# A change to a kernel

A Trainium2 kernel in raw Bass. Each change is traced through the code before it is run; then its result is given, and at the end why.

## The inputs

From the reference program:

~~~python
D_MODEL = 1024
BATCH = 1
SEQ = 1024
DEPTH = 2
HEAD_DIM = 64
BLOCK_Q = 128
NEG_INF = -1e30
RMS_EPS = 1e-6
MLA_HEADS = 8
MLA_NOPE_DIM = 64
MLA_ROPE_DIM = 32
MLA_V_DIM = 64
MLA_Q_RANK = 256
MLA_KV_RANK = 128
ROPE_THETA = 10000.0
FOX_HEADS = 8
DIL_GROUPS = ((128, 1), (512, 4), (2048, 16))
DIL_HEADS = 4
DIL_WIDTH = 3 * DIL_HEADS * HEAD_DIM
NSA_HEADS = 4
NSA_CMP_LEN = 32
NSA_CMP_STRIDE = 16
NSA_CMP_HIDDEN = 256
NSA_SEL_BLOCK = 64
NSA_TOPK = 16
NSA_WINDOW = 512
NSA_FORCE_SCORE = 1e9
T5_BUCKETS = 32
T5_MAX_DIST = 2048
T5_HEADS = 3 * DIL_HEADS + NSA_HEADS
D_FF = 4 * D_MODEL
PLE_DIM = 256
EVEN_IN_SIZES = (MLA_Q_RANK, MLA_KV_RANK, MLA_ROPE_DIM,
                 FOX_HEADS * HEAD_DIM, FOX_HEADS * HEAD_DIM, FOX_HEADS * HEAD_DIM, FOX_HEADS)
EVEN_IN_WIDTH = MLA_Q_RANK + MLA_KV_RANK + MLA_ROPE_DIM + 3 * FOX_HEADS * HEAD_DIM + FOX_HEADS
EVEN_OUT_WIDTH = MLA_HEADS * MLA_V_DIM + FOX_HEADS * HEAD_DIM
N_EVEN = (DEPTH + 1) // 2
~~~

The reference program's inputs, by name, type and shape:

~~~text
x: float32 [1, 1024, 1024]
p: float32 [2, 1, 1024, 256]
positions: int32 [1, 1024]
t5_bias: float32 [32, 16]
ev_w_in: float32 [1, 1024, 1960]
ev_q_norm: float32 [1, 256]
ev_w_uq: float32 [1, 256, 768]
ev_kv_norm: float32 [1, 128]
ev_w_ukv: float32 [1, 128, 1024]
ev_forget_bias: float32 [1, 8]
ev_w_out: float32 [1, 1024, 1024]
od_w_in: float32 [1, 1024, 2956]
od_cmp_pos_k: float32 [1, 32, 64]
od_cmp_pos_v: float32 [1, 32, 64]
od_cmp_w1_k: float32 [1, 2048, 256]
od_cmp_w2_k: float32 [1, 256, 64]
od_cmp_w1_v: float32 [1, 2048, 256]
od_cmp_w2_v: float32 [1, 256, 64]
od_w_out: float32 [1, 512, 1024]
norm_mix_pre: float32 [2, 1024]
norm_mix_post: float32 [2, 1024]
norm_mlp_pre: float32 [2, 1024]
norm_mlp_post: float32 [2, 1024]
w_mlp_up: float32 [2, 1024, 4096]
w_mlp_down: float32 [2, 4096, 1024]
ple_norm: float32 [2, 1024]
w_ple_gate: float32 [2, 1024, 1024]
w_ple_proj: float32 [2, 256, 1024]
~~~

## The kernel

This version passes the check below. Parts that the changes do not touch are left out, as marked.

~~~python
import math
from contextlib import ExitStack
import numpy as np
import concourse.bass as bass
from concourse import mybir
F32 = mybir.dt.float32
F32R = mybir.dt.float32r
I32 = mybir.dt.int32
ALU = mybir.AluOpType
ACT = mybir.ActivationFunctionType
P = 128
S = 1024
D = 1024
DC = D // P
NB = S // P
HALF = 512
HD = 64
# ... lines 18 to 29 left out
def unit_plan():
    full = lambda kind, idx, step=0, src="x": (8, src, [(kind, idx, step)])
    mlp = [full("up", c) for c in range(HID_GROUP)]
    mlp += [(4, "hid", [("down", 2 * j, 0), ("down", 2 * j + 1, 0)]) for j in range(DC // 2)]
    segs = []
    def rest(l):
# ... lines 36 to 38 left out
        segs.append((f"ple{l}", 1, [(2, "p", [("ple", 4 * a + j, 0) for j in range(4)]) for a in range(2)]))
        segs.append((f"gate{l}", 1, [full("gate", c) for c in range(DC)]))
    segs.append(("in0a", 1, [full("cq", 0), full("cq", 1), full("cq", 2), full("misc", 0)]))
    segs.append(("in0p", 1, [full("foxs", 0), full("foxs", 1)]))
    segs.append(("in0d", 1, [full("foxs", 2), full("foxs", 3)]))
    segs.append(("in0b", 2, [full("foxs", 4, 2), full("foxs", 5, 2)]))
    segs.append(("in0c", 2, [full("fox", 0, 2), full("fox", 1, 2)]))
    segs.append(("up0", 1, [(2, "cq", [(("uqn", "uqr")[j % 2], 2 * a + j // 2, 0) for j in range(4)]) for a in range(2)]
# ... lines 47 to 57 stand in the diff
    return segs
EXTRA = {"in0a": [("brow", 0), ("brow", 1), ("brow", 2)], "in1c": [("gt", 0)]}
# ... lines 60 to 66 stand in the diff
DVE_ALL = 17
ACT_RELEASES = {"gt", "uqn", "ukv", "out", "ple", "brow"}
DVE_RELEASES = {"cq", "misc", "fox", "foxs", "odd", "odds", "oddk", "dil", "up", "down", "gate", "uqr", "ukw"}
SPLIT = {"foxs", "odds", "oddk"}
STORED = {"fox", "odd"} | SPLIT
class Tile:
    def __init__(self, kind, idx, no, prev):
        self.kind, self.idx, self.no = kind, idx, no
# ... lines 75 to 84 left out
        if kind in STORED:
# ... lines 86 to 90 left out
        self.no, self.k, self.src, self.tiles, self.tiles_end = no, k, src, tiles, tiles_end
class Seg:
    def __init__(self, name, n, iters):
        self.name, self.n, self.iters = name, n, iters
def build_segments(extra_before):
    segs, extras, tiles, units = {}, {}, [], []
# ... lines 97 to 101 left out
        iters = []
# ... lines 103 to 110 left out
        segs[name] = Seg(name, n, iters)
# ... lines 112 to 134 left out
DILATED = ("d1", "d4", "d16")
NSA = ("cmp", "sel", "win")
SMALL = DILATED + ("cmp",)
TURN_LAG, VALUE_LAG = 2, 5
# ... lines 139 to 146 left out
    if kind in ("fox", "mla", "sel"):
# ... lines 148 to 161 left out
        self.no, self.job, self.e, self.i = no, job, e, i
        self.kind = job.kind
        self.blocks = blocks_of(job.kind, i)
# ... lines 165 to 170 left out
        self.no, self.job, self.e, self.c, self.tasks, self.buf = no, job, e, c, tasks, no % 2
        self.k0 = min(t.blocks[0] for t in tasks)
# ... lines 173 to 178 left out
        self.no, self.job, self.e, self.h, self.tasks, self.chunks = no, job, e, h, tasks, chunks
class Job:
    def __init__(self, no, kind, pair):
        self.no, self.kind, self.pair, self.slot = no, kind, pair, no % 2
        self.chunk = {"fox": 4 + pair, "mla": pair}.get(kind, pair if kind in DILATED else 2 + pair)
        self.tasks, self.chunks, self.halves, self.vgroups = [], [], [], []
class Phase:
    pass
def build_attention():
    jobs, tasks, chunks, halves = [], [], [], []
# ... lines 189 to 191 left out
        ph = Phase()
        ph.name, ph.jobs, ph.tasks = name, [], []
        for kind, pair in plan:
# ... lines 195 to 244 left out
    for t in tasks:
        last = tasks[t.no - 1].kind if t.no else t.kind
        if (t.kind in SMALL) != (last in SMALL):
            run0 = t.no
        if (t.kind in SMALL, t.kind in DILATED) != (last in SMALL, last in DILATED):
# ... lines 250 to 267 left out
    for ph in phases.values():
        ts = ph.tasks
        ph.steps = []
        get = lambda k: ts[k] if 0 <= k < len(ts) else None
        merging = []
        for s in range(len(ts) + VALUE_LAG + 2 + MERGE_PIECES + 2 * NB):
            st = Phase()
            st.logits, st.turn, st.values, st.norm, st.out, st.start = get(s), get(s - TURN_LAG), None, None, None, None
            if st.logits and st.logits.first_of_head and st.logits.e == 0:
                st.start = st.logits.job
            ended = get(s - VALUE_LAG)
            if ended and ended is ended.chunk.tasks[1]:
                st.values = ended.chunk
                if ended.chunk.closes:
                    st.norm = ended.chunk.half
            st.out = ph.steps[-1].norm if ph.steps else None
            st.merge = [(j, s - s0) for j, s0 in merging if 0 < s - s0 <= MERGE_PIECES]
# ... lines 285 to 290 stand in the diff
                    for k in range(DC):
                        if 5 * m + UNIT_STEPS[k] == i:
                            (st.early if k == DC - 1 else st.late).append((3 * n + m, k))
                            if k == DC - 1:
                                st.ended = 3 * n + m
            if st.logits and st.logits.i in SPLIT_STEPS:
                here, e = st.logits.job, st.logits.e
                target = here if e == 0 else ph.jobs[ph.jobs.index(here) + 1] if here is not ph.jobs[-1] else None
# ... lines 299 to 313 left out
    for ph in phases.values():
        end = Phase()
        end.tasks, end.chunks = ph.tasks[-1].no + 1, ph.jobs[-1].chunks[-1].no + 1
# ... lines 317 to 319 left out
        last = ph.jobs[-1].halves[-1]
        end.xl, end.fin, end.cor, end.whole = last.xl, last.fin, last.cor, last.whole
        ph.end = end
    return phases, groups
def wait(eng, sem, value):
    if value > 0:
        eng.wait_ge(sem, value)
def program(nc, ins, out):
    segs, extras, tiles, units = build_segments(EXTRA)
    phases, pt_groups = build_attention()
    ctx = ExitStack()
    with ctx:
        nc_base = 16512 // 32 * 32
        def sb(name, shape, kb, dt=F32):
            return nc.alloc_sbuf_tensor_at(name, shape, dt, offset=nc_base + int(kb * KB))
        def sem(name):
            return ctx.enter_context(nc.semaphore(name))
        H = sb("H", [P, DC, S], 0)
        XH = sb("XH", [P, DC, S], 32, F32R)
        XL = sb("XL", [P, DC, S], 64, F32R)
# ... lines 340 to 344 left out
        T = sb("T", [P, 2, S], 160)
        HALVES = sb("HALVES", [P, 2, 2, S], 160, F32R)
        TL, QR = HALVES[:, 0], HALVES[:, 1]
        Q = sb("Q", [P, 2, S], 168)
        R = sb("R", [P, S], 176)
        RAW = sb("RAW", [P, 2, S], 180)
        WH = sb("WH", [P, 2, S], 188, F32R)
# ... lines 352 to 368 left out
        X1L = sb("X1L", [P, DC, S], 96, F32R)
# ... lines 370 to 373 left out
        SPREAD = [sb("SPREAD0", [P, HALF], 178), sb("SPREAD1", [P, HALF], 46)]
        RQ = sb("RQ", [P, S], 28)
        RK = sb("RK", [P, S], 76)
# ... lines 377 to 383 stand in the diff
        PF = sb("PF", [P, 2, 3, 256], 72)
        CORR = sb("CORR", [P, HALF], 176)
        O = sb("O", [P, S], 92)
        DU = [sb("DU0", [P, 3, S], 160), sb("DU1", [P, 3, S], 48)]
# ... lines 388 to 393 left out
        CMPMASK = sb("CMPMASK", [P, NB * HD], 92)
# ... lines 395 to 398 left out
        HIDU = sb("HIDU", [P, 2, 2, HD], 51)
        W2K = sb("W2K", [P, 2, P], 52)
# ... lines 401 to 407 stand in the diff
        IDENT = sb("IDENT", [P, P], o)
        ONES = sb("ONES", [P, P], o + 0.5)
        IDR = sb("IDR", [P, P], o + 1, F32R)
        MKR = sb("MKR", [P, P], o + 1.5, F32R)
        GAINS = sb("GAINS", [P, 10, DC], o + 2)
# ... lines 413 to 418 left out
        KCH = sb("KCH", [P, HD], o + 3, F32R)
        KCL = sb("KCL", [P, HD], o + 3.25, F32R)
# ... lines 421 to 423 left out
        ACC = ps("ACC", [P, 2, S])
        TR = ps("TR", [P, 2, HALF])
        OP = ps("OP", [P, 2, HALF])
# ... lines 427 to 454 left out
        s_evD = sem("s_evD")
# ... lines 456 to 463 left out
        s_sq = sem("s_sq")
# ... lines 465 to 470 left out
        s_xh = sem("s_xh")
        s_x = sem("s_x")
# ... lines 473 to 489 left out
        s_qk = sem("s_qk")
# ... lines 491 to 502 left out
        s_ox = sem("s_ox")
        s_pm = sem("s_pm")
# ... lines 505 to 508 left out
        s_hsp = sem("s_hsp")
        s_hre = sem("s_hre")
        s_bd = sem("s_bd")
        s_vst = sem("s_vst")
        s_cb = sem("s_cb")
        s_w1 = sem("s_w1")
        s_cu = sem("s_cu")
# ... lines 516 to 519 left out
        s_hidf = sem("s_hidf")
        s_gl = sem("s_gl")
        s_ge = sem("s_ge")
# ... lines 523 to 528 stand in the diff
        s_dw = sem("s_dw")
        s_cmp = sem("s_cmp")
        s_cl = sem("s_cl")
# ... lines 532 to 535 left out
        rounds = [("x", 8), ("cq", 2), ("ckv", 1), ("m0", 2), ("h0", 8), ("n0", 2), ("g0", 8), ("x1", 8),
# ... lines 537 to 540 left out
        for no, (name, n) in enumerate(rounds):
            rnd[name] = (no, q0, n)
            q0 += n
        squares, n_sq = {}, 0
# ... lines 545 to 548 left out
        applies, x0 = {}, 0
        for name, n in (("x", 8), ("cq", 3), ("h0", 8), ("g0", 8), ("x1", 8), ("h1", 8), ("g1", 8)):
            applies[name] = x0
# ... lines 552 to 554 left out
        EVEN, ODD = phases["even"].end, phases["odd"].end
        segs_first = {n: segs[g].iters[0][0] for n, g in
                      {"x": "in0a", "h0": "mlpa0", "g0": "gate0", "x1": "in1p", "h1": "mlpa1", "g1": "gate1"}.items()}
# ... lines 558 to 564 stand in the diff
            if t.kind == "uqr" and t.idx % 2 == 0:
                prior = t
            n_up = max(n_up, up_slot[t] + 1)
        def up_buffer(t):
            return HALVES[:, up_slot[t] % 4 // 2, up_slot[t] % 2].bitcast(F32)
        def up_free(eng, t):
            n, last = up_slot[t], tiles[seg_end["in0c"] - 1]
            if n < 4:
                eng.wait_ge(s_store[n % 2], 16 * last.store[n % 2])
# ... lines 574 to 577 left out
        def score_bank(t, c0=0, c1=None):
            c1 = t.w if c1 is None else c1
            if t.small:
                return ACC[:, t.acc // 2, t.acc % 2 * HALF + c0:t.acc % 2 * HALF + c1]
            return ACC[:, t.acc, c0:c1]
        def rows_of_head(e):
            return slice(e * HD, (e + 1) * HD)
# ... lines 585 to 615 left out
        def _(sp):
# ... lines 617 to 622 left out
            def weights(name, units_of=slice(None)):
                seg = segs[name]
                def body(it):
                    for pos in range(len(seg.iters[0]))[units_of]:
                        us = [row[pos] for row in seg.iters]
                        slot = us[0].no % 2
# ... lines 629 to 653 left out
            def attention(name):
                ph = phases[name]
# ... lines 656 to 673 left out
                    sp.dma_start(ZS[:], z_sums[j.pair].rearrange("g m e (p i) -> p (g m e) i", i=NB)).then_inc(s_zr, 16)
                def weights_in(j):
                    p = j.pair
# ... lines 677 to 683 stand in the diff
                if name == "odd":
                    for n in range(6):
                        if n < 4:
                            weights("mix", slice(3 * n + 3, 3 * n + 4))
                        if n:
                            sums_out(dilated[n - 1])
                            if dilated[n - 1].kind == "d16":
# ... lines 691 to 698 left out
                for j in ph.jobs:
# ... lines 700 to 717 left out
                    for e in range(2):
# ... lines 719 to 731 left out
                                sp.wait_ge(s_tile, seg_end["mix"])
# ... lines 733 to 737 left out
                        if last_bias:
                            last = last_bias.tasks[-1 if last_bias.kind in DILATED else NB * e + NB - 1]
# ... lines 740 to 783 left out
            sp.wait_ge(s_x, applies["cq"] + 3)
# ... lines 785 to 795 left out
            p_load(0)
            weights("ple0")
# ... lines 798 to 808 stand in the diff
            for which in range(2):
                src = y_odd[6, 64 * which:64 * which + 64]
                sp.dma_start(CMPX[0:64, which, 0:S], src).then_inc(s_cl, 16)
                sp.dma_start(CMPX[64:128, which, 0:S - 1], src[:, 1:S]).then_inc(s_cl, 16)
# ... lines 813 to 826 stand in the diff
            attention("odd")
            weights("out1")
# ... lines 829 to 835 left out
        def _(pool):
# ... lines 837 to 843 left out
            def weights(name, after=None, units_of=slice(None)):
                seg = segs[name]
                def body(it):
                    for pos in range(len(seg.iters[0]))[units_of]:
                        us = [row[pos] for row in seg.iters]
                        slot = us[0].no % 2
                        need(pool, s_raw[slot], [16 * (u.no // 2 + 1) for u in us], it)
                        need(pool, s_tile, [units[u.no - 2].tiles_end if u.no > 1 else 0 for u in us], it)
                        nc.gpsimd.tensor_copy(WH[:, slot], RAW[:, slot]).then_inc(s_whi, 1)
# ... lines 853 to 866 left out
            def attention(name, out):
                ph = phases[name]
                def split_unit(u):
                    slot = u.no % 2
# ... lines 871 to 876 left out
                def split_head(j, e, pieces):
                    for piece in pieces:
                        part, half, low = piece // 4, piece // 2 % 2, piece % 2
                        raw, cols = (RQ, RK)[part], slice(half * HALF, (half + 1) * HALF)
                        hi, lo = QK[:, e, 2 * part, cols], QK[:, e, 2 * part + 1, cols]
                        if piece == 0:
                            pool.wait_ge(s_mq, 16 * j.raw[e])
                            pool.wait_ge(s_qk, j.before.tasks[NB * e + NB - 1].no + 1)
                        if not low:
                            nc.gpsimd.tensor_copy(hi, raw[:, cols]).then_inc(s_phi2, 1)
                            continue
                        pool.wait_ge(s_phi2, j.ops[e] - 3 + piece // 2)
                        nc.gpsimd.tensor_tensor(lo, raw[:, cols], hi.bitcast(F32), ALU.subtract).then_inc(s_ops, 1)
                def outputs(h):
# ... lines 891 to 893 left out
                    cols = slice(h.h * HALF, (h.h + 1) * HALF)
# ... lines 895 to 897 left out
                    if j.kind == "sel":
                        nc.gpsimd.tensor_tensor(total, total, O[:, cols], ALU.add).then_inc(s_xl, 1)
                        return
                    if j.kind == "win":
                        pool.wait_ge(s_xl, h.xl_before)
                        nc.gpsimd.tensor_tensor(total, total, O[:, cols], ALU.add).then_inc(s_xo, 1)
# ... lines 904 to 906 left out
                    nc.gpsimd.tensor_tensor(xl, total, xh.bitcast(F32), ALU.subtract).then_inc(s_xl, 1)
                def spread(h):
                    c0 = h.tasks[0].col % 16 - NB
                    src = RL[:].rearrange("p (e x) -> p x e", e=2)[:, c0:c0 + 4].unsqueeze(3).to_broadcast([P, 4, 2, HD])
                    pool.wait_ge(s_rl, h.rl)
# ... lines 912 to 917 stand in the diff
                        return
                    if k == 0:
                        pool.wait_ge(s_dw, 16 * 6 * (p + 1))
# ... lines 921 to 927 stand in the diff
                        for g in range(2):
                            nc.gpsimd.tensor_tensor(DU[p][:, g, cols], DU[p][:, g, cols], DW[:, g, cols], ALU.mult)\
                                .then_inc(s_pm, 1)
                    elif k == 1:
                        nc.gpsimd.tensor_tensor(DU[p][:, 2, cols], DU[p][:, 2, cols], DW[:, 2, cols], ALU.mult).then_inc(s_pm, 1)
                        pool.wait_ge(s_pm, m + 2)
                        nc.gpsimd.tensor_tensor(u, u, DU[p][:, 1, cols], ALU.add).then_inc(s_pm, 1)
                    elif k == 2:
# ... lines 936 to 946 stand in the diff
                    if st.ended is not None and st.ended + 2 < len(mix):
                        split_unit(mix[st.ended + 2])
                    if st.logits is ph.tasks[-5]:
# ... lines 950 to 955 stand in the diff
                        outputs(st.out)
                    for j, k in st.merge:
# ... lines 958 to 960 left out
            last = tiles[seg_end["up0"] - 1]
            pool.wait_ge(s_evD, last.dve)
# ... lines 963 to 978 left out
            pool.wait_ge(s_tile, seg_end["gate0"])
            pool.wait_ge(s_split, segs["in1p"].iters[0][-1].no + 1)
# ... lines 981 to 996 left out
        def _(pe):
# ... lines 998 to 1005 left out
            def three_pass(acc, k0, kn, ws, wl_, xh, xl, first, last):
                mm = None
                for k in range(k0, kn):
                    for w, x in ((ws, xh), (ws, xl), (wl_, xh)):
                        for h in range(2):
                            mm = nc.tensor.matmul(acc[:, h * HALF:(h + 1) * HALF], w(k), x[:, k, h * HALF:(h + 1) * HALF],
# ... lines 1012 to 1014 left out
            def compress():
# ... lines 1016 to 1018 left out
                for which, acc in ((0, OP), (1, TR)):
                    for c in range(2):
                        for m in range(16):
                            col = (m % 4) * 256 + c * P
                            mm = nc.tensor.matmul(acc[:, c, 0:HD], W1[:, 4 * which + m // 4, col:col + P],
# ... lines 1024 to 1061 left out
            def stats(name, chunks):
                no, q, n = rnd[name]
                for c in chunks:
# ... lines 1065 to 1067 left out
                    for h in range(2):
                        mm = nc.tensor.matmul(OP[:, h], ONES[:], Q[:, (q + c) % 2, h * HALF:(h + 1) * HALF],
                                              start=c == 0, stop=c == n - 1)
                    mm.then_inc(s_st, 1)
            def stats_summed(name):
                no, q, n = rnd[name]
                for c, src in enumerate((SUM, Q[:, 1])):
# ... lines 1075 to 1079 left out
                    for h in range(2):
                        mm = nc.tensor.matmul(OP[:, h], ONES[:], src[:, h * HALF:(h + 1) * HALF], start=c == 0,
                                              stop=c == 1)
                    mm.then_inc(s_st, 1)
            def first_unit(name, skip=(), then=None):
                def ready(pe, k, it, us, m):
                    if us[0] is segs_first[name]:
                        if k and k - 1 not in skip:
                            stats(name, [k - 1])
                        pe.wait_ge(s_x, applies[name] + k + 1)
# ... lines 1090 to 1101 left out
            def attention(name):
                ph = phases[name]
                def turn_v(j):
                    for g, vg in enumerate(j.vgroups):
                        if g == 0 and j.kind in DILATED:
                            pe.wait_ge(s_evD, dil[3 * dilated.index(j) + 2].dve)
# ... lines 1108 to 1113 left out
                        tr.then_inc(s_tr, 1)
                def logits(t):
                    kind, e, w = t.kind, t.e, t.w
# ... lines 1117 to 1127 stand in the diff
                    elif t.first_of_head and kind == "cmp":
                        pe.wait_ge(s_cmpq[t.job.pair], 64)
                    elif t.first_of_head:
                        pe.wait_ge(s_head[e], 16 * t.job.head[e])
                    span = lambda x, b0, m: x[:, b0 * P:b0 * P + m]
                    q, ql = (span(QK[:, e, m], t.i, P) for m in (t.job.place, 1))
                    if kind == "cmp":
                        kh, kl = KCH[:], KCL[:]
                    else:
                        kh, kl = (span(QK[:, e, 2 + m], t.blocks[0], w) for m in range(2))
                    passes = [(q, kh), (ql, kh), (q, kl)] if kind == "mla" else [(q, kh), (q, kl)]
                    for c0 in range(0, w, HALF):
                        c1 = min(w, c0 + HALF)
                        masked = kind == "fox" and c1 == w
                        for m, (x, k) in enumerate(passes):
                            mm = nc.tensor.matmul(score_bank(t, c0, c1), x, k[:, c0:c1], start=m == 0,
                                                  stop=m == len(passes) - 1 and not masked)
                        if masked:
                            mm = nc.tensor.matmul(score_bank(t, w - P, w), IDR[:], MKR[:], start=False, stop=True)
                    mm.then_inc(s_qk, 1)
# ... lines 1148 to 1157 left out
                def values(c):
# ... lines 1159 to 1165 left out
                    if j.kind in DILATED:
                        for n, (k, c0, c1) in enumerate(order):
                            mm = nc.tensor.matmul(OP[:, c.half.no % 2, col + c0:col + c1], VF[:, j.slot, k],
# ... lines 1169 to 1172 left out
                    for n, (k, c0, c1) in enumerate(order):
                        for hl in range(2):
# ... lines 1175 to 1177 left out
                            mm = nc.tensor.matmul(OP[:, c.half.no % 2, col + c0:col + c1], v, pt,
# ... lines 1179 to 1190 left out
                def project(u, k):
                    t, slot = u.tiles[0], u.no % 2
# ... lines 1193 to 1249 left out
            for g in range(3):
                t = extras["in0a"][g]
                evacuated([t], 0)
                for h in range(2):
                    c0 = g * S + h * HALF
                    c1 = min(BROW_N, c0 + HALF)
                    mm = nc.tensor.matmul(ACC[0:16, t.pair, h * HALF:h * HALF + c1 - c0], T5[:], ONEHOT[:, c0:c1],
                                          start=True, stop=True)
                mm.then_inc(s_tile, 1)
# ... lines 1259 to 1265 left out
            pe.wait_ge(s_x, applies["cq"] + 3)
# ... lines 1267 to 1270 left out
            weights("in1q")
            pe.wait_ge(s_cl, 16 * 8)
            t = extras["in1c"][0]
            evacuated([t], 0)
            for i in range(NB):
                tr = nc.tensor.transpose(ACC[:, t.pair, i * 12:(i + 1) * 12], GTT[:, i * P:(i + 1) * P],
                                         IDENT[0:12, 0:12])
# ... lines 1278 to 1284 stand in the diff
                    nc.tensor.matmul(OP[:, 0, 0:HD], W2K[:, c], HIDU[:, 0, c], start=c == 0, stop=c == 1)
                for c in range(2):
                    mm = nc.tensor.matmul(OP[0:HD, 1, 0:HD], HIDU[:, 1, c], W2V[:, c], start=c == 0, stop=c == 1)
                mm.then_inc(s_kc, 1)
            weights("in1c", keys_of_blocks)
            last = tiles[seg_end["in1c"] - 1]
            pe.wait_ge(s_evD, last.dve)
            pe.wait_ge(s_evA, last.act)
            attention("odd")
            pe.wait_ge(s_ox, 4)
            layer_end(1)
        @block.scalar
        def _(act):
            def square(name, c, src):
# ... lines 1299 to 1301 left out
                nc.scalar.activation(Q[:, q % 2], src, ACT.Square).then_inc(s_sq, 1)
            def square_summed(name, c, src):
# ... lines 1304 to 1310 left out
                nc.scalar.activation(Q[:, c % 2], src, ACT.Square).then_inc(s_sq if c == 7 else s_sqs, 1)
            def root(name, dst):
                no, q, n = rnd[name]
                act.wait_ge(s_st, q + n)
                nc.scalar.activation(dst[:], OP[:].rearrange("p h s -> p (h s)"), ACT.Ln, bias=CONST[:, 0:1],
                                     scale=1.0 / ((DC if name in summed else n) * P)).then_inc(s_ln, 1)
# ... lines 1317 to 1321 left out
            def tile_loop(name, fn):
                seg = segs[name]
                def body(it):
                    for pos in range(len(seg.iters[0])):
                        us = [row[pos] for row in seg.iters]
                        for m in range(len(us[0].tiles)):
                            fn([u.tiles[m] for u in us], it)
# ... lines 1329 to 1338 stand in the diff
                    if t.kind == "uqr" and t.idx % 2 == 0:
                        return
                    n = up_slot[t]
                    if t.kind in ("uqn", "ukv"):
                        act.wait_ge(s_tile, t.no + 1)
                        up_free(act, t)
                        nc.scalar.activation(up_buffer(t), ACC[:, t.pair], ACT.Copy).then_inc(s_evA, 1)
# ... lines 1346 to 1348 left out
                    else:
                        act.wait_ge(s_evD, t.dve)
# ... lines 1351 to 1356 left out
                if t.kind in SPLIT:
                    nc.scalar.activation(QR[:, t.pair], TL[:, t.pair].bitcast(F32), ACT.Copy).then_inc(s_hi, 1)
# ... lines 1359 to 1375 left out
            def attention(name):
                ph = phases[name]
                def correction(h):
                    rows, other = rows_of_head(h.e), rows_of_head(1 - h.e)
# ... lines 1380 to 1386 left out
                def copy_v(j):
                    for g, vg in enumerate(j.vgroups if j.kind not in DILATED else ()):
# ... lines 1389 to 1392 left out
                        nc.scalar.activation(hi, TR[:, vg.ring].rearrange("p (b e f) -> p b e f", b=4, e=2),
                                             ACT.Copy).then_inc(s_ptA, 1)
                def turned(t):
                    c = t.chunk
                    m = c.tasks.index(t)
                    for g in t.groups if t.kind not in DILATED else ():
                        act.wait_ge(s_tr, g.tr)
                        wait(act, s_pv, c.no - 1)
                        if t.kind == "cmp":
                            nc.scalar.activation(PTC[:, c.buf, 0, m * P:(m + 1) * P], TR[0:HD, g.ring, 0:P],
                                                 ACT.Copy).then_inc(s_ptA, 1)
                            continue
                        k0 = t.blocks[0] - c.k0 + g.first
                        nc.scalar.activation(PT[:, c.buf, 0, k0:k0 + g.n, m * P:(m + 1) * P],
                                             TR[:, g.ring, 0:g.n * P].rearrange("p (k q) -> p k q", q=P),
                                             ACT.Copy).then_inc(s_ptA, 1)
# ... lines 1409 to 1413 left out
                def merge(j, k):
                    if k == 8:
                        act.wait_ge(s_md, MERGE_STEPS * j.pair + 3)
# ... lines 1417 to 1423 stand in the diff
                    if st.out:
                        correction(st.out)
                    if st.start:
                        copy_v(st.start)
                    if st.turn is ph.tasks[0] and name == "even":
# ... lines 1429 to 1433 left out
                        turned(st.turn)
                    for j, k in st.merge:
# ... lines 1436 to 1441 stand in the diff
                act.wait_ge(s_ttr, end.tasks)
                wait(act, s_ops, end.ops)
                if name == "odd":
                    act.wait_ge(s_ox, 4)
                for c in range(DC):
# ... lines 1447 to 1449 left out
            act.dma_start(POS[:], bass.AP(ins["positions"].tensor, 0, [[0, P], [1, S]])).then_inc(s_pos, 16)
# ... lines 1451 to 1453 left out
            for g in range(3):
# ... lines 1455 to 1457 left out
                nc.scalar.activation(BRS[:, g * S:c1], ACC[0:16, t.pair, 0:c1 - g * S], ACT.Copy).then_inc(s_evA, 1)
# ... lines 1459 to 1463 left out
            for c in range(3):
                act.wait_ge(s_evD, segs["in0a"].iters[0][c].tiles[0].dve)
# ... lines 1466 to 1553 left out
            in1c = [t for u in segs["in1c"].iters[0] for t in u.tiles]
# ... lines 1555 to 1569 left out
        def _(dve):
            V_ = nc.vector
            steps = [0]
# ... lines 1573 to 1578 left out
            def low(x, src, gain, hi, lo):
# ... lines 1580 to 1599 left out
            def tile_loop(name, fn):
                seg = segs[name]
                def body(it):
                    for pos in range(len(seg.iters[0])):
                        us = [row[pos] for row in seg.iters]
# ... lines 1605 to 1607 left out
            def mlp(ts, it):
                t = ts[0]
                need(dve, s_tile, [y.no + 1 for y in ts], it)
                if t.kind == "up":
                    x = T[:, (t.up - 1) % 2]
                    need(dve, s_hid, [T_SLOTS + y.up - 2 for y in ts], it)
                    V_.scalar_tensor_tensor(out=x, in0=ACC[:, t.pair], scalar=0.0, in1=R[:], op0=ALU.max,
                                            op1=ALU.mult).then_inc(s_evD, 1)
                    need(dve, s_sqh, [y.up for y in ts], it)
                    V_.tensor_tensor(HL[:, t.idx], x, HH[:, t.idx].bitcast(F32), ALU.subtract).then_inc(s_hid, 1)
                else:
                    need(dve, s_evD, [y.dve - DC - HID_GROUP for y in ts], it)
                    V_.tensor_tensor(M[:, t.idx], M[:, t.idx], ACC[:, t.pair], ALU.add).then_inc(s_evD, 1)
            def project(ts, it):
                t = ts[0]
                need(dve, s_tile, [x.no + 1 for x in ts], it)
                if t.kind in ("cq", "misc"):
                    dst = CQ[:, t.idx] if t.kind == "cq" else MISC1[:, 0]
                    V_.tensor_tensor(dst, ACC[:, t.pair], R[:], ALU.mult).then_inc(s_evD, 1)
                    return
                if t.kind == "dil":
# ... lines 1629 to 1635 stand in the diff
                        dve.wait_ge(s_qk, j.same.tasks[-1].no + 1)
                    dst = RV[:] if m == 2 else QF[j.slot][:, m]
                    src, r = ACC[:, t.pair], R[:]
# ... lines 1639 to 1644 left out
                    V_.tensor_tensor(dst, src, r, ALU.mult).then_inc(s_evD, 1)
                    return
                need(dve, s_store[t.pair], [16 * x.slot_before[t.pair] for x in ts], it)
                dst = (TL if t.kind in SPLIT else QR)[:, t.pair].bitcast(F32)
                V_.tensor_tensor(dst, ACC[:, t.pair], R[:], ALU.mult).then_inc(s_evD, 1)
            def low_half(ts, it):
                t = ts[0]
                need(dve, s_hi, [x.split for x in ts], it)
                if t.kind == "oddk":
# ... lines 1654 to 1661 stand in the diff
                t = ts[0]
                if t.kind == "ukw":
                    dve.wait_ge(s_tile, t.no + 1)
                    up_free(dve, t)
                    V_.tensor_copy(up_buffer(t), ACC[:, t.pair]).then_inc(s_evD, 1)
# ... lines 1667 to 1669 left out
                if t.idx % 2 == 0:
                    up_free(dve, t)
                    dve.wait_ge(s_cs, 16 * 8)
                    V_.tensor_tensor(up_buffer(t), ACC[:, t.pair], COS[:], ALU.mult).then_inc(s_evD, 1)
                    return
                dve.wait_ge(s_rope, ROPE_KEY_STEPS + t.idx // 2)
                V_.tensor_tensor(KT[:], ACC[:, t.pair], SIN[:], ALU.mult).then_inc(s_evD, 1)
                dve.wait_ge(s_evD, t.dve)
                V_.tensor_tensor(up_buffer(t), up_buffer(t), KT[:], ALU.add).then_inc(s_rope, 1)
            def attention(name):
                ph = phases[name]
# ... lines 1681 to 1758 left out
                def outputs(h):
                    j, rows = h.job, rows_of_head(h.e)
# ... lines 1761 to 1763 left out
                    cols = slice(h.h * HALF, (h.h + 1) * HALF)
# ... lines 1765 to 1776 left out
                def merge(j, k):
                    n = MERGE_STEPS * j.pair
                    def step(no, ins):
                        ins.then_inc(s_md, 1)
# ... lines 1781 to 1794 left out
                for st in ph.steps:
# ... lines 1796 to 1799 left out
                    if st.logits:
                        scores(st.logits)
                    if st.out:
                        outputs(st.out)
                    for j, k in st.merge:
                        merge(j, k)
                    if st.turn:
# ... lines 1807 to 1812 stand in the diff
            c3 = float(np.float32(two_pi - c1 - c2))
            magic = float(3 << 22)
            dve.sem_inc(s_evD, 2)
            dve.wait_ge(s_const, 16 * N_CONST)
            V_.memset(RL[:, 0:1], 0.0).then_inc(s_hid, T_SLOTS)
            for c in range(DC):
# ... lines 1819 to 1880 left out
            def layer_end(l):
# ... lines 1882 to 1887 left out
                for t in (t for u in segs[f"mlpz{l}"].iters[0] for t in u.tiles):
                    mlp([t], 0)
                    if t.kind == "down" and t.idx == 4:
                        dve.wait_ge(s_phi, l + 1)
                        V_.tensor_tensor(XL[:, 6:8], PRAW[:], XH[:, 6:8].bitcast(F32), ALU.subtract).then_inc(s_p, 1)
# ... lines 1893 to 1895 left out
                for t in (u.tiles[0] for u in segs[f"gate{l}"].iters[0]):
# ... lines 1897 to 1899 left out
                    V_.tensor_tensor(x, ACC[:, t.pair], R[:], ALU.mult).then_inc(s_evD, 1)
# ... lines 1901 to 1908 left out
            tile_loop("in1p", projection)
            in1q = [t for u in segs["in1q"].iters[0] for t in u.tiles]
            projection(in1q[0:1], 0)
            dve.wait_ge(s_cl, 16 * 8)
            dve.wait_ge(s_cz, 2)
            for which in range(2):
                for m in range(16):
# ... lines 1916 to 1923 stand in the diff
            V_.tensor_scalar(g, g, CONST[:, 6:7], None, ALU.mult).then_inc(s_cmp, 1)
            dve.wait_ge(s_hidf, 2)
            n = [0]
            def gelu(ins):
                n[0] += 1
                ins.then_inc(s_gl, 1)
# ... lines 1930 to 1942 left out
            V_.tensor_tensor(KCL[:], OP[:, 0, 0:HD], KCH[:].bitcast(F32), ALU.subtract).then_inc(s_kcd, 1)
            for t in in1c:
                projection([t], 0)
            dve.wait_ge(s_hsp, 16 * DC)
# ... lines 1947 to 1955 left out
    def fill(kind, width, top, ok, step=1):
# ... lines 1957 to 1989 left out
def weight_stream(a):
    f = lambda w: np.asarray(w)[0]
    out = []
    def full(w, cols):
        x = np.zeros((D, P), np.float32)
        cols = np.asarray(cols)
        x[:, cols >= 0] = w[:, cols[cols >= 0]]
        out.append(x.reshape(DC, P, P).transpose(1, 0, 2).reshape(P, D))
# ... lines 1998 to 2018 left out
    def rest(l):
# ... lines 2020 to 2027 left out
        for c in range(8):
            full(np.asarray(a["w_ple_gate"])[l], r(c * P))
    rest(0)
    w = f(a["od_w_in"])
# ... lines 2032 to 2038 stand in the diff
    rest(1)
    return np.stack(out)
def layout(a):
    a = {k: np.asarray(v) for k, v in a.items()}
    cols = lambda g: g.reshape(-1, P).T
    m = constants()
    m["xT"] = a["x"][0].T.reshape(DC, P, S)
# ... lines 2046 to 2062 left out
def kernel(**inputs):
# ... lines 2064 to 2067 left out
    ins = {k: nc.dram_tensor(f"in_{k}", v.shape, mybir.dt.from_np(v.dtype), kind="ExternalInput").ap()
# ... lines 2069 to 2074 left out
~~~

## The check

Each version is built for the chip and then run in the instruction-level simulator with its race detector on. The run must end, and the outputs must be finite and agree with the reference within bounds. A version can fail by a data race, a semaphore race, a deadlock, NaN or inf, wrong values, a read of memory that it has not written, or a refusal by the build. The simulator fills memory that was never written with NaN and refuses most reads of bytes that still belong to an earlier tile.

## Change 1, to the kernel above

~~~diff
--- before.py
+++ after.py
@@ -47,11 +47,10 @@
                  + [(1, "ckv", [(("ukv", "ukw")[j % 2], j, 0) for j in range(8)])]))
     segs.append(("out0", 1, [full("out", c) for c in range(DC)]))
     rest(0)
-    segs.append(("in1p", 1, [full("odd", 6, 0, "x1"), full("odd", 7, 0, "x1"), full("dil", 0, 0, "x1"),
-                             full("dil", 1, 0, "x1")]))
-    segs.append(("in1q", 1, [full("dil", 2, 0, "x1"), full("odds", 12, 0, "x1"), full("odds", 13, 0, "x1"),
-                             full("oddk", 14, 0, "x1")]))
-    segs.append(("in1c", 1, [full("oddk", 15, 0, "x1")]))
+    segs.append(("in1p", 1, [full("odd", 6, 0, "x1"), full("odd", 7, 0, "x1"), full("odds", 12, 0, "x1"),
+                             full("odds", 13, 0, "x1")]))
+    segs.append(("in1q", 1, [full("oddk", 14, 0, "x1"), full("oddk", 15, 0, "x1")]))
+    segs.append(("in1c", 1, [full("dil", c, 0, "x1") for c in range(3)]))
     segs.append(("mix", 1, [full("dil", c, 0, "x1") for c in range(3, 18)]))
     segs.append(("out1", 1, [(4, "x", [("out", 2 * a, 0), ("out", 2 * a + 1, 0)]) for a in range(4)]))
     rest(1)
@@ -60,7 +59,7 @@
 GELU_STEPS = 6
 T_SLOTS = 2
 MERGE_STEPS = 8
-POOL_STEPS = 12
+POOL_STEPS = 10
 ROPE_KEY_STEPS = 3
 DVE_ANGLE = 10
 DVE_FZ = 11
@@ -285,6 +284,7 @@
             if st.logits and st.logits is st.logits.job.tasks[-1] and st.logits.kind == "d16":
                 merging.append((st.logits.job, s + 2 * NB * st.logits.job.pair))
             st.split, st.early, st.late, st.ended = None, [], [], None
+            st.low = ph.steps[-1].ended if ph.steps else None
             if st.logits and st.logits.kind in DILATED:
                 n, i = divmod(s, 2 * NB)
                 for m in range(3 if n < 5 else 0):
@@ -377,7 +377,9 @@
         QK = sb("QK", [P, 2, 4, S], 96, F32R)
         VS = sb("VS", [P, 2, NB, 2 * P], 128, F32R)
         PT = sb("PT", [P, 2, 2, 8, 256], 144, F32R)
-        QF = [sb("QF0", [P, 2, S], 8), sb("QF1", [P, 2, S], 16)]
+        QH = [sb("QH0", [P, 2, S], 32, F32R), sb("QH1", [P, 2, S], 8, F32R)]
+        QL = [sb("QL0", [P, 2, S], 64, F32R), sb("QL1", [P, 2, S], 16, F32R)]
+        QF = [sb("QF0", [P, 2, S], 64), sb("QF1", [P, 2, S], 16)]
         BIASD = sb("BIASD", [P, 2, 2, 256], 28)
         PTC = sb("PTC", [HD, 2, 2, 256], 172, F32R)
         VF = sb("VF", [P, 2, NB, P], 40)
@@ -401,7 +403,7 @@
         W2V = sb("W2V", [P, 2, HD], 53)
         POSC = sb("POSC", [P, 16, 2], 54)
         GTT = sb("GTT", [12, S], 55)
-        W1 = sb("W1", [P, 8, S], 64)
+        W1 = sb("W1", [P, 8, S], 0)
         BRS = sb("BRS", [16, BROW_N], 108)
         ONEHOT = sb("ONEHOT", [33, BROW_N], 120)
         o = 204.0
@@ -523,6 +525,9 @@
         s_md = sem("s_md")
         s_zs = [sem(f"s_zs{g}") for g in range(3)]
         s_zr = sem("s_zr")
+        s_qh = sem("s_qh")
+        s_ql = sem("s_ql")
+        s_px = sem("s_px")
         s_cmpq = [sem("s_cmpq0"), sem("s_cmpq1")]
         s_biasd = [sem("s_biasd0"), sem("s_biasd1")]
         s_zw = sem("s_zw")
@@ -558,7 +563,7 @@
         seg_end = {n: s.iters[-1][-1].tiles_end for n, s in segs.items()}
         dilated = [j for j in phases["odd"].jobs if j.kind in DILATED]
         mix = segs["mix"].iters[0]
-        dil = [t for name in ("in1p", "in1q", "mix") for u in segs[name].iters[0] for t in u.tiles if t.kind == "dil"]
+        dil = [t for name in ("in1c", "mix") for u in segs[name].iters[0] for t in u.tiles if t.kind == "dil"]
         up_slot, n_up = {}, 0
         for t in (t for u in segs["up0"].iters[0] for t in u.tiles):
             up_slot[t] = up_slot[prior] if t.kind == "uqr" and t.idx % 2 else n_up
@@ -677,7 +682,7 @@
                     sp.wait_ge(s_md, MERGE_STEPS * (p + 1))
                     sp.dma_start(z_weights[p].rearrange("g e (p i) -> p (g e) i", i=NB), ZW[:]).then_inc(s_zw, 16)
                     sp.wait_ge(s_zw, 16 * (p + 1))
-                    wait(sp, s_ox, 2 * p)
+                    wait(sp, s_pm, POOL_STEPS * p)
                     for g in range(3):
                         for e in range(2):
                             load(DW[rows_of_head(e), g], z_weights[p, g, e:e + 1].to_broadcast([HD, S]), s_dw)
@@ -798,11 +803,12 @@
             weights("gate0")
             weights("in1p")
             sp.wait_ge(s_tile, seg_end["gate0"])
-            for which in range(2):
-                sp.dma_start(W1[:, 4 * which:4 * which + 4], ins["w1"][which]).then_inc(s_w1, 16)
             sp.dma_start(POSC[:], ins["posc"]).then_inc(s_cl, 16)
             sp.dma_start(W2K[:], ins["w2k"]).then_inc(s_cl, 16)
             sp.dma_start(W2V[:], ins["w2v"]).then_inc(s_cl, 16)
+            sp.wait_ge(s_hsp, 16 * DC)
+            for which in range(2):
+                sp.dma_start(W1[:, 4 * which:4 * which + 4], ins["w1"][which]).then_inc(s_w1, 16)
             weights("in1q", slice(0, 1))
             for t in (u.tiles[0] for u in segs["in1p"].iters[0][0:2]):
                 sp.wait_ge(s_store[t.pair], 16 * t.store[t.pair])
@@ -813,14 +819,13 @@
             sp.dma_start(GTT[:], y_odd[7, 0:12]).then_inc(s_cl, 16)
             weights("in1q", slice(1, None))
             weights("in1c")
-            sp.wait_ge(s_hsp, 16 * DC)
             sp.wait_ge(s_bd, 16 * 6)
+            sp.wait_ge(s_cu, 1)
             dilated_bias(dilated[0])
             dilated_bias(dilated[1])
+            sp.dma_start(CMPMASK[:], ins["cmpmask"]).then_inc(s_bd, 16)
             weights("mix", slice(0, 3))
-            sp.wait_ge(s_cu, 1)
-            sp.dma_start(CMPMASK[:], ins["cmpmask"]).then_inc(s_bd, 16)
-            last = tiles[seg_end["in1c"] - 1]
+            last = tiles[seg_end["in1q"] - 1]
             sp.wait_ge(s_store[0], 16 * last.store[0])
             sp.wait_ge(s_store[1], 16 * last.store[1])
             sp.wait_ge(s_vst, 32)
@@ -912,6 +917,13 @@
                     wait(pool, s_nrm, h.spread - 2)
                     nc.gpsimd.tensor_copy(SPREAD[h.spread % 2][:].rearrange("p (t e f) -> p t e f", t=4, e=2), src)\
                         .then_inc(s_spread, 1)
+                def merged(p, h):
+                    cols, n = slice(h * HALF, (h + 1) * HALF), 2 * p + h + 1
+                    pool.wait_ge(s_pm, 5 * n)
+                    nc.gpsimd.tensor_copy(XH[:, p, cols], DU[p][:, 0, cols]).then_inc(s_px, 1)
+                    pool.wait_ge(s_px, n)
+                    nc.gpsimd.tensor_tensor(XL[:, p, cols], DU[p][:, 0, cols], XH[:, p, cols].bitcast(F32), ALU.subtract)\
+                        .then_inc(s_ox, 1)
                 def merge(j, k):
                     p, k = j.pair, k - MERGE_FROM
                     if k < 0:
@@ -921,7 +933,7 @@
                         pool.wait_ge(s_ow, j.halves[-1].whole)
                     n = POOL_STEPS * p
                     h, k = k // 4, k % 4
-                    m = n + 6 * h
+                    m = n + 5 * h
                     cols = slice(h * HALF, (h + 1) * HALF)
                     u = DU[p][:, 0, cols]
                     if k == 0:
@@ -936,11 +948,8 @@
                         pool.wait_ge(s_pm, m + 4)
                         nc.gpsimd.tensor_tensor(u, u, DU[p][:, 2, cols], ALU.add).then_inc(s_pm, 1)
                     else:
-                        pool.wait_ge(s_pm, m + 5)
-                        nc.gpsimd.tensor_copy(XH[:, p, cols], u).then_inc(s_pm, 1)
-                        pool.wait_ge(s_pm, m + 6)
-                        nc.gpsimd.tensor_tensor(XL[:, p, cols], u, XH[:, p, cols].bitcast(F32), ALU.subtract)\
-                            .then_inc(s_ox, 1)
+                        if p:
+                            merged(p, h)
                 for u in mix[0:2] if name == "odd" else ():
                     split_unit(u)
                 for st in ph.steps:
@@ -950,6 +959,10 @@
                         weights(out, units_of=slice(0, 2))
                     if st.split:
                         split_head(*st.split)
+                    for h in range(2) if name == "odd" else ():
+                        if st.logits is dilated[5].tasks[4 + 4 * h]:
+                            pool.wait_ge(s_qk, dilated[4].tasks[-1].no + 1)
+                            merged(0, h)
                     if st.turn and st.turn.i % 4 == 3 and st.turn.e == 1 and st.turn.kind not in DILATED:
                         spread(st.turn.half)
                     if st.out:
@@ -1117,11 +1130,13 @@
                     wait(pe, s_ttr, t.acc_free)
                     if kind in DILATED:
                         if t.first_of_head and e == 0:
-                            pe.wait_ge(s_evD, dil[3 * dilated.index(t.job) + 1].dve)
-                        rows = rows_of_head(e)
-                        q = QF[t.job.slot][rows, 0, t.i * P:(t.i + 1) * P]
-                        k = QF[t.job.slot][rows, 1, t.blocks[0] * P:t.blocks[0] * P + w]
-                        nc.tensor.matmul(score_bank(t), q, k, start=True, stop=True).then_inc(s_qk, 1)
+                            pe.wait_ge(s_ql, 2 * dilated.index(t.job) + 2)
+                        rows, slot, k0 = rows_of_head(e), t.job.slot, t.blocks[0] * P
+                        q, ql = (x[slot][rows, 0, t.i * P:(t.i + 1) * P] for x in (QH, QL))
+                        k, kl = (x[slot][rows, 1, k0:k0 + w] for x in (QH, QL))
+                        for m, (x, y) in enumerate(((q, k), (ql, k), (q, kl))):
+                            mm = nc.tensor.matmul(score_bank(t), x, y, start=m == 0, stop=m == 2)
+                        mm.then_inc(s_qk, 1)
                         return
                     if t.first_of_head and kind == "mla":
                         pe.wait_ge(s_ops, t.job.ops[e])
@@ -1278,7 +1293,7 @@
             tr.then_inc(s_tile, 1)
             compress()
             def keys_of_blocks(pe, k, it, us, m):
-                if k != 6:
+                if us[0] is not segs["in1c"].iters[0][1] or k:
                     return
                 pe.wait_ge(s_gl, GELU_STEPS)
                 for c in range(2):
@@ -1329,10 +1344,17 @@
                 run(act, seg.n, body)
             def wide(t):
                 return ACC[:, t.pair]
+            def high_half(t):
+                n, m = divmod(t.idx, 3)
+                if m < 2:
+                    slot = dilated[n].slot
+                    act.wait_ge(s_evD, t.dve)
+                    nc.scalar.activation(QH[slot][:, m], QF[slot][:, m], ACT.Copy).then_inc(s_qh, 1)
             up_kinds = ("uqn", "uqr", "ukv", "ukw")
             def store(ts, it):
                 t = ts[0]
                 if t.kind == "dil":
+                    high_half(t)
                     return
                 step = ts[1].idx - ts[0].idx if len(ts) > 1 else 0
                 if t.kind in up_kinds:
@@ -1417,7 +1439,7 @@
                         nc.scalar.activation(ZD[:], ZD[:], ACT.Exp, scale=-1.0).then_inc(s_mg, 1)
                 for st in ph.steps:
                     if name == "odd" and st.logits and st.logits is dilated[0].tasks[8]:
-                        last = tiles[seg_end["in1c"] - 1]
+                        last = tiles[seg_end["in1q"] - 1]
                         for k in range(2):
                             act.wait_ge(s_store[k], 16 * last.store[k])
                         act.wait_ge(s_vst, 32)
@@ -1436,6 +1458,8 @@
                         merge(j, k)
                     if st.logits:
                         probabilities(st.logits)
+                    if st.ended is not None:
+                        high_half(mix[st.ended].tiles[0])
             def reload_h(name, src):
                 end = phases[name].end
                 act.wait_ge(s_tr, end.turned)
@@ -1629,7 +1653,7 @@
                     n, m = divmod(t.idx, 3)
                     j = dilated[n]
                     if n == 0:
-                        dve.wait_ge(s_hsp, 16 * DC)
+                        dve.wait_ge(s_hidf, 2)
                     elif m == 2:
                         dve.wait_ge(s_tr, dilated[n - 1].vgroups[-1].tr)
                     elif j.same:
@@ -1654,8 +1678,17 @@
                     dve.wait_ge(s_vst, 16 * (t.idx - 13))
                 V_.tensor_tensor(TL[:, t.pair], TL[:, t.pair].bitcast(F32), QR[:, t.pair].bitcast(F32),
                                  ALU.subtract).then_inc(s_lo, 1)
+            def dilated_low(t):
+                n, m = divmod(t.idx, 3)
+                if m < 2:
+                    slot = dilated[n].slot
+                    dve.wait_ge(s_qh, 2 * n + m + 1)
+                    V_.tensor_tensor(QL[slot][:, m], QF[slot][:, m], QH[slot][:, m].bitcast(F32),
+                                     ALU.subtract).then_inc(s_ql, 1)
             def projection(ts, it):
                 project(ts, it)
+                if ts[0].kind == "dil":
+                    dilated_low(ts[0])
                 if ts[0].kind in SPLIT:
                     low_half(ts, it)
             def rotate(ts, it):
@@ -1807,6 +1840,8 @@
                         low_turned(st.turn)
                         if st.turn.i % 4 == 3:
                             inverse_sums(st.turn.half)
+                    if st.low is not None:
+                        dilated_low(mix[st.low].tiles[0])
             two_pi = 2 * math.pi
             c1 = 6.28125
             c2 = float(np.float32(np.round((two_pi - c1) * 2 ** 20) / 2 ** 20))
@@ -1916,8 +1951,7 @@
                     last = V_.tensor_scalar(CBF[:, which, m], CMPX[:, which, 2 * m:2 * m + 16 * 63 + 1:16],
                                             POSC[:, m, which:which + 1], None, ALU.add)
             last.then_inc(s_cb, 1)
-            for t in in1q[1:]:
-                projection([t], 0)
+            projection(in1q[1:2], 0)
             in1c = [t for u in segs["in1c"].iters[0] for t in u.tiles]
             dve.wait_ge(s_evA, extras["in1c"][0].act)
             g = GT[:, 0].rearrange("p (h b) -> p h b", b=3)[:, :, 0]
@@ -2032,7 +2066,7 @@
     full(w, r(20 * P))
     full(w, r(23 * P, 12) + [-1] * 116)
     dil = [m * 6 + 2 * g + p for p in range(2) for g in range(3) for m in range(3)]
-    for c in dil[0:3] + [18, 19, 21, 22] + dil[3:]:
+    for c in [18, 19, 21, 22] + dil:
         full(w, r(c * P))
     for c in range(4):
         span(f(a["od_w_out"]), 4, 2 * c * P, 2)
~~~

### Trace

1. The hunks, in order.
 - `segs`: odds 12/13 move to in1p, oddk 14/15 to in1q, dil 0-2 to in1c.
 - `POOL_STEPS` goes from 12 to 10.
 - `st.low` is the previous step's `ended`.
 - QH0 at 32, QL0/QF0 at 64, QH1 at 8, QL1/QF1 at 16.
 - W1 moves from 64 to 0.
 - Semaphores `s_qh`, `s_ql`, `s_px` are new.
 - The `dil` list is rebuilt.
 - The DW load waits on `s_pm` instead of `s_ox`.
 - SP loads W1 after `s_hsp`, and the biases after `s_cu`. The final store waits name in1q.
 - Pool gains `merged`; merge counts become 5 per half.
 - PE makes three F32R passes, and `keys_of_blocks` moves.
 - ACT gains `high_half`, DVE gains `dilated_low`, dil job 0 waits on `s_hidf`, and the host weight order changes.

2. Host order against units. The list before is 20P and 23P (odd 6, 7). Then come 18, 19, 21, 22, which are odds 12, 13 and oddk 14, 15, and then the 18 dil entries. The new segments read in that order: in1p 6, 7, 12, 13; in1q 14, 15; in1c dil 0..2; mix 3..17. Equal.

3. ACC parity. Before: 4+4+1 tiles plus the GT extra is 10 ahead of mix. After: 4+2+3+1 is 10. Mix keeps its tile numbers.

4. Memory in KiB. QH0 is 32..40, VF 40..48, QF0/QL0 64..72, PF 72..78, QH1 8..16, QF1/QL1 16..24, BIASD 28..32, W1 0..32. QF and QL coincide on purpose, so does the low write destroy data too early? DVE writes QF and increments `s_evD`. ACT waits `act.wait_ge(s_evD, t.dve)`, copies to QH and increments `s_qh`. DVE waits `s_qh >= 2*n+m+1`, then subtracts in place. For dil 0, 1, 3, 4 the values are 1, 2, 3, 4, one increment each. ACT has finished reading QF by then, and DVE's own write is ordered through ACT. Closed.

5. Slot reuse. Job 2 reuses slot 0 while job 1 runs. `dve.wait_ge(s_qk, j.same.tasks[-1].no + 1)` stands in front of the QF write, and the QH write follows through `s_evD`. The PE matmuls that read all four operands of job 0 are counted by that `s_qk`, placed on the last pass. Covered.

6. PE readiness. Job n waits `s_ql >= 2n+2`: 2, 4, ..., 12. ACT handles `mix[st.ended]` at the end of its step, and DVE `mix[st.low]` one step later. Both happen inside the previous job for m = 0 and 1, so no wait points at PE's future. Whether DVE's attention loop calls `project` or `projection` on mix tiles is in left-out lines. The printed lines do not decide it.

7. The three passes write `score_bank(t)`, one bank, start on m = 0 and stop on m = 2. By the Trainium skill's PSUM page the first clears the bank's bits, and the other two accumulate. Operands share the rows of head e. Both are F32R. Legal.

8. W1 at 0..32 sits on H. The load waits `s_tile >= gate0 end` and `s_hsp >= 16*DC`, so H is written out first. Could the x1 split still be reading H? `weights("in1p")` only implies early splits, not the last apply, so the order rests on what the spill waits for, which is left out. Old writes over H came after in1p matmuls had consumed x1. This stays an open risk, unproved.

9. W1 overwritten by others. BIASD at 28..32 is now loaded after `s_cu`. Dil 0 waits `s_hidf >= 2` before any QF write; QF1 and QH1 come later on DVE and through `s_evD`. CMPMASK at 92 no longer meets W1. CMPX and CBF addresses are left out.

10. The in1q/in1c boundary. DVE now meets oddk 14 before CBF and needs ACT's `s_hi` and the `s_vst` store. Could ACT be behind the GT evacuation? In the passing code DVE's low half of odds 12 already needed ACT before it could empty the next ACC tile, which PE needed ahead of the GT transposes. ACT therefore serves in1q first. SP's CMPX loads wait for the stores of tiles 6 and 7; `in1p[0:2]` still names those. `s_cl` receives 3+4+1 = 8 DMAs, 128, as awaited.

11. Keys. The hook runs at the second in1c unit, k = 0. PE finishes dil 0 in ACC, waits `s_gl`, then writes OP. DVE forms KCL, then projects dil 0, which frees the bank for dil 2. PE's second tile needs only the GT bank, which ACT evacuates. ACT's KCH had to precede its in1c store before as well, since DVE's KCL came before the projection. No cycle.

12. Pool counts. Per half: two multiplies, one multiply plus one add, one add, which is 5. Pair 0 ends at 10, pair 1 halves at 15 and 20. `merged` waits 5n with n = 1, 2, 3, 4, and `s_px` reaches 1, 2, 3, 4 in the same order. `s_ox` still ends at 4.

13. The delayed `merged(0, h)` runs at job 5, tasks 4 and 8, about steps 84 and 88. It writes XH[:,0] (QH0) and XL[:,0] (QL0) after `s_qk` of job 4's last task, the last reader of slot 0. Pair 1 writes 36..40 and 68..72, later still. Pair 0's merge starts after step 47, so its pieces are due by step 84 unless `MERGE_PIECES`, left out, exceeds about 36. Job 5 uses slot 1.

14. DW reload for pair 1 waits `s_pm >= 10`. All reads of DW by pair 0 are its multiplies, which come before the tenth increment. DU0 stays live until about step 88; pair 1 writes DU1. Ordered.

15. Final waits. SP and ACT name in1q's last tile for `s_store`, which is right since in1c stores nothing. PE waits for in1c's last `dve` and `act` counts, still after the dil 2 evacuation.

16. Weighing. No printed line gives a fault. The riskiest new access is the early W1 load over H, closed for the spill by `sp.wait_ge(s_hsp, 16 * DC)` and only indirectly for the x1 split's reads. The second is the in-place QF/QL pair, closed by `s_qh`. A pass is forecast; if it fails, a race on H is the likeliest first failure.

Verdict before the run: it passes the check (chance of passing: 70 in 100).

### Result

The version failed with a data race.

~~~text
RaceCondition: Single-core race (core 0)
WRITE(W1_121) without proper synchronization with prior op READ(H_49) which is DVE instruction #823, but this WRITE is only synchronized with DVE instructions through #822. The current op is SDMA packets on HWDGE queue of SP (qSPDynamicHW) engines 0,1,2,3,4,5,6,7,8,9,10,11,12,13,14,15 (#233 on engine 0).
Prior Instruction I-18134 : DVE TensorScalarPtr wait:S[s_xh]>=35 out=[dt.float32r@X1L_79_set+7168:[[8192, 128], [1, 1024]]] in=[dt.float32@H_49_set+7168:[[8192, 128], [1, 1024]], dt.float32@GAINS_128_set+15:[[80, 128], [1, 1]], dt.float32@X1H_78_set+7168:[[8192, 128], [1, 1024]]] op0=AluOpType.mult reverse0=False op1=AluOpType.subtract reverse1=False apply_transpose=False is_tensor_scalar_addr=False is_scalar_tensor_tensor=True is_tensor_tensor_scan=False negate_second_output=False  update:S[s_x]++1
Current Instruction I-548 :  SP DMACopy out=[dt.float32@W1_121_set+4096:[[8192, 128], [1, 4096]]] in=[dt.float32@in_w1_set+524288:[[4096, 128], [1, 4096]]] queue=qSPDynamicHW mode=Copy oob_is_err=True cce_op=AluOpType.bypass single_packet=False ant_dge_precooked=True  update:S[s_w1]+=16
~~~

## Trying a fix

Step 8 left this risk open. SP's `W1` write covers 16..32 KiB; `H_49` +7168 is chunk 7, read by DVE #823 after `s_xh>=35`. `s_hsp` counts the spill. A repair must order W1 behind that instruction's `s_x`, which is `applies["x1"] + DC`.

~~~diff
--- before.py
+++ after.py
@@ -808,4 +808,5 @@
             sp.dma_start(W2V[:], ins["w2v"]).then_inc(s_cl, 16)
             sp.wait_ge(s_hsp, 16 * DC)
+            sp.wait_ge(s_x, applies["x1"] + DC)
             for which in range(2):
                 sp.dma_start(W1[:, 4 * which:4 * which + 4], ins["w1"][which]).then_inc(s_w1, 16)
~~~

The count is 27 + 8 = 35, reached by the increment on the racing DVE instruction, so all eight x1 reads of H precede both W1 loads. All in1p weights are already issued before the wait, so it should close no cycle. Left-out lines still hide the addresses of CMPX and CBF and the value of MERGE_PIECES; a second fault in the new buffers or merge order is the main risk. Chance of passing: 77 in 100.

The patched version failed with a data race.

~~~text
RaceCondition: Single-core race (core 0)
WRITE(W1_121) without proper synchronization with prior op READ(H_49) which is Activation instruction #627, but this WRITE is only synchronized with Activation instructions through #626. The current op is SDMA packets on HWDGE queue of SP (qSPDynamicHW) engines 0,1,2,3,4,5,6,7,8,9,10,11,12,13,14,15 (#233 on engine 0).
Prior Instruction I-15286 : ACT Activation wait:S[s_st]>=37 out=[dt.float32@Q_59_set:[[2048, 128], [1, 1024]]] in=[dt.float32@H_49_set+7168:[[8192, 128], [1, 1024]], 0, 1, 0] func=ActivationFunctionType.Square  update:S[s_sq]++1
Current Instruction I-549 :  SP DMACopy out=[dt.float32@W1_121_set+4096:[[8192, 128], [1, 4096]]] in=[dt.float32@in_w1_set+524288:[[4096, 128], [1, 4096]]] queue=qSPDynamicHW mode=Copy oob_is_err=True cce_op=AluOpType.bypass single_packet=False ant_dge_precooked=True  update:S[s_w1]+=16
~~~

### A second try, on top of the first

The first fault is gone, but the patch fell short: DVE #823 is now ordered, and another reader of the same chunk that it hid shows. ACT #627 squares `H_49` +7168 and raises `s_sq`; no wait of SP ahead of the `W1` loads covers it, since `s_x` counts the applies and not the squares. Its wait `s_st>=37` fits chunk 7 of x1: the printed rounds put x1 at 8+2+1+2+8+2+8 = 31, so the square is number 38 and PE's sum over it raises `s_st` to 39. That sum reads `Q`, and likely waits for `s_sq` in a left-out line, as the passing data flow needs. The early W1 load, moved onto H, set it off. The repair waits for the round's full `s_st`, as `root` does; the `squares` counts behind `s_sq` are left out.

~~~diff
--- before.py
+++ after.py
@@ -809,4 +809,5 @@
             sp.wait_ge(s_hsp, 16 * DC)
             sp.wait_ge(s_x, applies["x1"] + DC)
+            sp.wait_ge(s_st, rnd["x1"][1] + rnd["x1"][2])
             for which in range(2):
                 sp.dma_start(W1[:, 4 * which:4 * which + 4], ins["w1"][which]).then_inc(s_w1, 16)
~~~

SP now waits for `s_st>=39`, after all eight squares of x1, and keeps the waits for the applies and the spill, so the printed readers of H are covered. The sum is needed for R before the in1p tiles can leave ACC, and the in1p weights are already issued, so no cycle is expected. A left-out reader of H, the hidden addresses of CMPX and CBF, or MERGE_PIECES could still bring a later fault. Chance of passing: 72 in 100.

The patched version passed the check.

Both reported pairs are gone, and the count 39 holds. The patch cures the fault and keeps W1 on H; it was not run on a chip. It gives up any overlap of the W1 loads with the last sum. That the sum waits for `s_sq` was a guess at left-out lines, marked likely. "the square is number 38" holds counting the rounds' sums from zero; its sum is the 39th. The first try's "all eight x1 reads of H" held for the applies, not for all the squares. The `s_st` wait was not run without the `s_x` wait.

## Why change 1 failed

A completed spill proves that H was copied out. It does not prove that another reader is done. The same rule decides the second fault: the apply and the square are separate readers on separate engines, and a count of one covers the other only where it follows it; the last apply does not follow the last square.

`weights("in1p")` does not help. What SP's raw loads wait for is in left-out lines. By the two slots, the last two of the four need only the splits of in1p's first two units, and apart from their raw loads those splits wait, in the printed lines, only for tiles of units before in1p. Before the change W1 lay at 64, off H, so neither reader needed a wait there.

The rule comes from the messages and the code. By the Trainium skill's architecture page, unsynced access to the same memory is a real hazard. A chip could give DVE W1 bytes in place of H; not run.

The trace in hindsight. Step 8 found the place, "Could the x1 split still be reading H?", and left it "an open risk, unproved" on the ground that the spill's own waits were left out. Its question named the split only, not the squares, which the second run showed to read H as well. Step 16 then said "No printed line gives a fault" and forecast a pass, while calling the same access closed "only indirectly".

The printed code went further. The printed SP lines from `weights("gate0")` to the W1 load hold no `s_x` wait and no wait for an in1p tile. The Pool line with `units[u.no - 2].tiles_end` shows that the splits of in1p's first two units need only older tiles.

In the passing kernel the load at 28, BIASD, stood after SP's `s_store` waits for in1p tiles, whose matmuls need every x1 chunk through `pe.wait_ge(s_x, applies[name] + k + 1)`. The W1 load stood ahead of those store waits before the change too; the change moved its destination onto H and left it ahead of them. The trace noted that the old writes came later but did not apply that as the test. The patched version places both missing waits ahead of the load.

To carry over. When a DMA destination moves onto a buffer that was just spilled, list every reader of the old buffer on every engine and find, on the issuing queue ahead of the load, a wait that counts or follows each reader's last instruction. The spill's completion semaphore covers the spill and what the spill itself was ordered after, and no other compute reader of the buffer.
